# A change to a kernel

A Trainium2 kernel in raw Bass. Each change is traced through the code before it is run; then its result is given, and at the end why.

## The inputs

From the reference program:

~~~python
D_MODEL = 2048
BATCH = 1
SEQ = 256
DEPTH = 1
HEAD_DIM = 128
MOBA_HEADS = D_MODEL // (2 * HEAD_DIM)
MOBA_BLOCK = 256
MOBA_TOPK = 3
MOBA_Q_CHUNK = 64
DIFF_HEADS = D_MODEL // (4 * HEAD_DIM)
DIFF_V_DIM = 2 * HEAD_DIM
DIFF_Q_BLOCK = 128
ROT_DIM = HEAD_DIM // 4
ROPE_THETA = 500000.0
D_FF = 4 * D_MODEL
PLE_DIM = 256
NORM_EPS = 1e-6
MOBA_WIDTH = MOBA_HEADS * HEAD_DIM
DIFF_QK_WIDTH = DIFF_HEADS * 2 * HEAD_DIM
DIFF_V_WIDTH = DIFF_HEADS * DIFF_V_DIM
IN_WIDTH = 3 * MOBA_WIDTH + 2 * DIFF_QK_WIDTH + DIFF_V_WIDTH + 2 * D_MODEL
F32 = jnp.float32
D_MIX = D_MODEL
MLSTM_HEADS = 4
MLSTM_HEAD_DIM = (D_MIX // 2) // MLSTM_HEADS
MLSTM_WIDTH = MLSTM_HEADS * MLSTM_HEAD_DIM
MLSTM_CHUNK = 64
FOX_HEADS = 8
FOX_HEAD_DIM = (D_MIX - MLSTM_WIDTH) // FOX_HEADS
FOX_WIDTH = FOX_HEADS * FOX_HEAD_DIM
FOX_BLOCK = 128
D_FF_2 = ((8 * D_MODEL // 3 + 255) // 256) * 256
CONV_WIDTH = 3
EPS = 1e-6
IN_TOTAL = sum(IN_SIZES)
_drawn_inputs = setup_inputs
def setup_inputs(seed=0):
    out = dict(first_inputs(seed))
    for name, value in second_inputs(seed + 1).items():
        if name != "x":
            out[name + "_2"] = value
    return out
def setup_inputs(seed=0):
    import zlib
    import numpy as np
    out = dict(_drawn_inputs(seed))
    spreads = {}
    factors = {'diff_subln_g': 3.875,
     'g_mix_post': 4.005,
     'g_mlp_pre': 4.309,
     'g_mlp_post': 5.126,
     'g_ple_pre': 8.0,
     'g_ple_post': 5.414,
     'mix_norm_g_2': 6.448,
     'mlstm_out_g_2': 47.173,
     'fox_q_g_2': 8.0,
     'fox_k_g_2': 8.0,
     'ffn_norm_g_2': 6.694,
     'conv_b_2': 8.0,
     'ple_norm_g_2': 64.0,
     'p_2': 2.802,
     'w_ple_gate_2': 4.215,
     'w_ple_proj_2': 2.804}
    for name, (base, spread) in spreads.items():
        noise = np.random.default_rng([zlib.crc32(name.encode()), seed]).standard_normal(out[name].shape)
        drawn = base * np.exp(spread * noise) if base else spread * noise
        out[name] = __import__('jax').numpy.asarray(drawn.astype(out[name].dtype))
    for name, factor in factors.items():
        out[name] = (out[name] * factor).astype(out[name].dtype)
    return out
~~~

## The kernel

This version passes the check below. Parts that the changes do not touch are left out, as marked.

~~~python
from contextlib import ExitStack
import numpy as np
import concourse.bass as bass
from concourse import mybir
F32 = mybir.dt.float32
F32R = mybir.dt.float32r
ALU = mybir.AluOpType
ACT = mybir.ActivationFunctionType
P = 128
TOK = 256
DM = 2048
KT = DM // P
COL = 256
WIDE = 512
RING = 4
HALF = 4
LEAD = 3
# ... lines 18 to 24 left out
CONST_COLS = {}
def constants():
    parts, at = [], 0
# ... lines 28 to 64 left out
class At:
    def __init__(self, name, i=0, per_g=0, per_u=0, g=0, u=0, outer_turn=0, outer_units=0, outer_cross=0):
        self.g, self.u = G0[name] + g, U0[name] + u
        self.turn = i * (per_g // RING) + outer_turn
        self.units = i * per_u + outer_units
        self.cross = self.u - WIDE0[name]
        self.cross_units = i * per_u + outer_cross
    def halves(self, m):
        return 2 * self.g + m + 2 * RING * self.turn
    def unit(self, u):
        return self.u + u + self.units
    def crossed(self, u):
        return self.cross + u + self.cross_units
class Chain:
    def __init__(self, sem):
        self.sem, self.n, self.dyn = sem, 0, 0
    def step(self, ins):
        ins.then_inc(self.sem, 1)
# ... lines 83 to 109 left out
def two_blocks(nc, a, out):
# ... lines 111 to 113 left out
    def sem(name):
        return ctx.enter_context(nc.semaphore(name))
# ... lines 116 to 118 left out
    X1 = sb("X1", [P, KT, 2, TOK], F32R)
    X2 = sb("X2", [P, KT, 2, TOK], F32R)
    G = sb("G", [P, KT, TOK])
    E = sb("E", [P, KT, TOK])
# ... lines 123 to 129 left out
    gain_rows = sb("gain_rows", [P, 2, WIDE])
# ... lines 131 to 140 left out
    G_tok, E_tok = (b[:, :, :].rearrange("p k t -> p (k t)").rearrange("p (q d) -> p q d", q=2) for b in (G, E))
    t_tok = t[:, :, :, :].rearrange("p a b c -> p (a b c)").rearrange("p (q c) -> p q c", q=2)
# ... lines 143 to 151 left out
    G_MAX, G_FLOOR, G_DECAY = G[:, 0:4, :], G[:, 4:8, :], G[:, 8:16, :]
    def const(name, rows=P):
        lo, hi = CONST_COLS[name]
        return con[0:rows, lo:hi]
    ident, mask, mask_t, tri = (const(n) for n in ("ident", "mask", "mask_t", "tri_ones"))
# ... lines 157 to 160 left out
    pw = ctx.enter_context(nc.psum_tensor("pw", [P, 4, 512], F32))
# ... lines 162 to 168 left out
    def vec(name, k):
        c = col[name]
        return cols[:, bass.ds(c + k, 1)]
    raw_landed = [sem(f"raw_landed{k}") for k in range(RING)]
    const_landed, cols_landed, p_landed = (sem(n) for n in ("const_landed", "cols_landed", "p_landed"))
    first_half_landed, h_landed = [sem(f"first_half_landed{k}") for k in range(2)], sem("h_landed")
    x_landed = [sem(f"x_landed{c}") for c in range(4)]
    squares, x_squared = sem("squares"), sem("x_squared")
    x_sum_ready, col_turned = sem("x_sum_ready"), sem("col_turned")
    gain_row_landed, gain_used = [sem(f"gain_row_landed{k}") for k in range(2)], sem("gain_used")
    diag_ready, row_done, row_ready = sem("diag_ready"), sem("row_done"), sem("row_ready")
    gate_w_landed = sem("gate_w_landed")
    pair_used = sem("pair_used")
    hi_done, lo_done, half_used = sem("hi_done"), sem("lo_done"), sem("half_used")
    cross_done, evac_done = sem("cross_done"), sem("evac_done")
    x_turned, eps_ready, zeros_ready = sem("x_turned"), sem("eps_ready"), sem("zeros_ready")
# ... lines 185 to 192 stand in the diff
    scores_done, logits_done, exp_done, probs_ready = (sem(n) for n in ("scores_done", "logits_done", "exp_done", "probs_ready"))
    probs_turned, pt_ready, pv_done = sem("probs_turned"), sem("pt_ready"), sem("pv_done")
    o_raw, o_squares, o_sums, o_root, o_normed, o_hi, o_ready = (sem(n) for n in ("o_raw", "o_squares", "o_sums", "o_root", "o_normed", "o_hi", "o_ready"))
    sig_done, gated, ple_gated, out_ready = (sem(n) for n in ("sig_done", "gated", "ple_gated", "out_ready"))
    conv_done, hid_done, hid_hi, hid_ready = (sem(n) for n in ("conv_done", "hid_done", "hid_hi", "hid_ready"))
    max_rows_left, floor_rows_left, decay_rows_left = (sem(n) for n in ("max_rows_left", "floor_rows_left", "decay_rows_left"))
    max_rows_landed, floor_rows_landed, decay_rows_landed = (
        sem(n) for n in ("max_rows_landed", "floor_rows_landed", "decay_rows_landed"))
    gates, gate_split_hi, gate_split_lo = sem("gates"), sem("gate_split_hi"), sem("gate_split_lo")
    wt_arg, wt_done, pt_gated, den_done, den_abs = (sem(n) for n in ("wt_arg", "wt_done", "pt_gated", "den_done", "den_abs"))
    qk_squares, qk_root, qk_normed, qk_turned, q_ready, k_ready = (
        sem(n) for n in ("qk_squares", "qk_root", "qk_normed", "qk_turned", "q_ready", "k_ready"))
    out_landed = sem("out_landed")
    ple_left, ple_back = sem("ple_left"), sem("ple_back")
    act_steps, dve_steps, pool_steps = sem("act_steps"), sem("dve_steps"), sem("pool_steps")
    def plan(units):
        rows = []
        for u, (form, op, k0, counts) in enumerate(units):
            for q, n in enumerate(counts):
                rows.append((u, form, op, k0 + sum(counts[:q]), n, q == 0, q == len(counts) - 1))
        return rows
    full1 = ("features", X1, 0, (4, 4, 4, 4))
    tokens1 = ("tokens", X1, 0, (4, 4, 4, 4))
    wide1, wide2 = ("wide", X1, 0, 8 * (2,)), ("wide", X2, 0, 8 * (2,))
# ... lines 217 to 219 left out
    OUT1 = GATE = plan([wide1, wide1])
# ... lines 221 to 232 left out
    def _(sp):
# ... lines 234 to 241 left out
        def wide(at, g, w, col0, row0=0, rows=2048):
            for q in range(rows // 512):
                load(at, g + q, w[bass.ds(row0 + q * 512, 512), bass.ds(col0, WIDE)])
        def unit(at, g, w, col0, row0=0, rows=2048):
            step = rows // 2 if rows >= 1536 else rows
            for q in range(rows // step):
                load(at, g + q, w[bass.ds(row0 + q * step, step), bass.ds(col0, COL)])
# ... lines 249 to 351 left out
    def _(pool):
        steps = Chain(pool_steps)
        def gain_row(j, gain):
            pool.dma_start(gain_rows[:, j % 2, :], a[gain][0][(j % 4) * WIDE:(j % 4) * WIDE + WIDE].partition_broadcast(P)).then_inc(gain_row_landed[j % 2], 16)
# ... lines 356 to 372 left out
        for j in range(6, 12):
            pool.wait_ge(gain_used, j - 5)
# ... lines 375 to 395 left out
    def _(act):
        steps = Chain(act_steps)
        A = nc.scalar.activation
        def hi(at, m):
            k = 2 * at.g + m + LEAD
            if isinstance(at.turn, int) and k + 8 * at.turn in (0, 2):
                act.wait_ge(first_half_landed[k // 2], 16)
            else:
                act.wait_ge(raw_landed[(k // 2) % RING], 16 * (k // 2 // RING + 1) + 16 * at.turn)
            if not (isinstance(at.turn, int) and k + 8 * at.turn < RING):
                act.wait_ge(half_used, k - RING + 1 + 8 * at.turn)
            A(split[:, k % RING, :, 0, :], raw[:, (k // 2) % RING, HALF * (k % 2):HALF * (k % 2) + HALF, :], ACT.Copy).then_inc(hi_done, 1)
        def evac(at, m, u):
# ... lines 409 to 417 stand in the diff
                after(m)
        def gained_hi_tile(c, q):
            act.wait_ge(x_turned, TURNED3 + 2 * q + c + 1)
# ... lines 421 to 427 stand in the diff
        def row(r, bank, dst):
            act.wait_ge(row_done, r)
            A(dst, pw[:, bank, 0:TOK], ACT.Copy).then_inc(row_ready, 1)
        def square(k, c, tokens, tiles=(0, 1)):
            for q in tiles:
                if squared(k) or c or q:
                    act.wait_ge(squares, squared(k) + 2 * c + q)
                A(junk[:, :], tokens(q), ACT.Square, accum_out=norm_sq[:, k, q, c:c + 1]).then_inc(squares, 1)
        def square_h(k, c):
            square(k, c, lambda q: h[:, q, columns(c)])
        def gained_hi(e, c, gain):
            for pair in range(2):
                act.wait_ge(x_turned, turned(e) + 2 * c + pair + 1)
                for k in range(2):
                    kt = 4 * c + 2 * pair + k
                    ins = A(X1[:, kt, 0, :], pw[:, 2 * (c % 2) + pair, k * TOK:k * TOK + TOK], ACT.Copy, scale=vec(gain, kt))
                ins.then_inc(x1_hi, 1)
        act.wait_ge(eps_ready, 1)
        A(small[:, 62:63], eps_col, ACT.Sqrt)
        act.wait_ge(cols_landed, 16)
        for c in range(4):
            act.wait_ge(x_landed[c], 16)
            for kt in range(4 * c, 4 * c + 4):
                ins = A(X1[:, kt, 0, :], G[:, kt, :], ACT.Copy, scale=vec("g_mix_pre", kt))
                if kt % 2:
                    ins.then_inc(x1_hi, 1)
            if c < LEAD:
                hi(At("moba"), c - LEAD)
        def set_up_steps(m):
            if m < 2:
                for c in (2 * m, 2 * m + 1):
                    A(x_squares[c], G[:, 4 * c:4 * c + 4, :], ACT.Square).then_inc(x_squared, 1)
            if m == 5:
                act.wait_ge(sums_done, 1)
                A(rn[:, 0, :], pw[:, 0, 0:TOK], ACT.Sqrt, bias=eps_col, scale=1.0 / DM).then_inc(root_done, 1)
            if m == 9:
                act.wait_ge(lam_summed, 1)
                A(small[:, 22:24], pw[:, 1, 0:2], ACT.Exp).then_inc(lam_exps, 1)
# ... lines 466 to 472 left out
        def copy_pt(k, heads):
            for hh in range(heads):
                act.wait_ge(probs_turned, k + hh + 1)
                A(PT[:, hh, :], pw[:, hh, 0:384], ACT.Copy).then_inc(pt_ready, 1)
        def o_heads(k, tile):
            for hh in range(2):
                act.wait_ge(pv_done, k + hh + 1)
                A(X2[:, bass.ds(tile + hh, 1), 0, :], pw[:, 2 + hh, 0:TOK].unsqueeze(1), ACT.Copy).then_inc(o_hi, 1)
        def o_square(n):
            act.wait_ge(o_raw, n + 1)
            A(MX[:, 2:4, :], MX[:, 0:2, :], ACT.Square).then_inc(o_squares, 1)
        def o_norm(n):
            act.wait_ge(o_sums, n + 1)
            A(rn[:, 0, :], pw[:, 1, 0:TOK], ACT.Sqrt, bias=eps_col, scale=1.0 / 256).then_inc(o_root, 1)
        def o_pair(k, n, tile):
            act.wait_ge(o_normed, n + 1)
            A(X2[:, bass.ds(tile, 2), 0, :], MX[:, 0:2, :], ACT.Copy).then_inc(o_hi, 1)
        def gate_a(at, p):
            act.wait_ge(evac_done, at.unit(3) + 1)
            A(G[:, bass.ds(2 * p, 2), :], t[:, 1], ACT.Sigmoid).then_inc(sig_done, 1)
# ... lines 493 to 525 left out
        def branch(i):
            s = At("branch", i, 8, 6)
            def after(m):
# ... lines 529 to 533 left out
                if m in (3, 11):
                    n = m // 8
                    act.wait_ge(evac_done, s.unit(3 * n) + 1)
                    if not (isinstance(i, int) and i + n == 0):
                        act.wait_ge(gated, 2 * i + n)
                    A(sg[:, :, :], t[:, (s.u + 3 * n) % 2], ACT.Sigmoid).then_inc(sig_done, 1)
            each_half(s, BRANCH, after)
        def mix_hi(c):
            act.wait_ge(gated, 2 * c + 2)
            A(X1[:, 4 * c:4 * c + 4, 0, :], G[:, 4 * c:4 * c + 4, :], ACT.Copy).then_inc(x1_hi, 2)
# ... lines 544 to 547 left out
        def plain(name, rows, g=0, u=0, per=(4, 2), **outer):
# ... lines 549 to 551 left out
        def embed(k, operand):
            act.wait_ge(p_turned, k + 1)
            A(operand[:, :, 0, :], pw[:, 2, :].rearrange("p (a t) -> p a t", a=2), ACT.Copy).then_inc(p_hi, 1)
# ... lines 555 to 567 left out
        def proj_unit(at, u, g0):
# ... lines 569 to 572 left out
            act.wait_ge(evac_done, at.unit(u))
            s = (at.u + u) % 2
            A(E_tok[:, :, columns(u)], ps[:, 2 * s:2 * s + 2, :], ACT.Copy).then_inc(evac_done, 1)
# ... lines 576 to 587 left out
        def ffn1(b):
            first = isinstance(b, int) and b == 0
            outer = dict(outer_turn=b * 8, outer_units=b * 12, outer_cross=b * 8)
            def up(i):
                s = At("ffn1", i, 4, 2, **outer)
                def after(m):
# ... lines 594 to 606 left out
                    if m in ((5, 7) if first and isinstance(i, int) else (3, 7)):
# ... lines 608 to 610 left out
                        A(X2[:, bass.ds(4 * i + 2 * u, 2), 0, :], t[:, (s.u + u) % 2], ACT.Copy).then_inc(hid_hi, 1)
                each_half(s, TWO, after)
            def last_down(i):
                s = At("ffn1", i, 8, 2, g=16, u=8, **outer)
                def after(m):
                    if m % 8 == 7:
                        n = 2 * i + m // 8
                        act.wait_ge(evac_done, s.unit(m // 8) + 1)
                        square(3, n, lambda q: G_tok[:, q, columns(n)])
                each_half(s, DOWN, after)
            def end_by_tiles(s):
                last = lambda q: G_tok[:, q, columns(3)]
                for m in range(13):
                    hi(s, m)
                    if m == 7:
                        act.wait_ge(evac_done, s.unit(0) + 1)
                        square(3, 2, lambda q: G_tok[:, q, columns(2)])
                act.wait_ge(tile_summed, 1)
                square(3, 3, last, (0,))
                act.wait_ge(tile_sums, 1)
                A(norm_root[:, 3, 0:1], norm_ms[:, 3, 0:1], ACT.Sqrt, bias=eps_col, scale=1.0 / DM).then_inc(tile_root, 1)
                hi(s, 13)
# ... lines 633 to 641 stand in the diff
                up(0)
            loop(act, steps, 4, 0, up, start=int(first))
            if isinstance(b, int) and b == 3:
                last_down(0)
                end_by_tiles(At("ffn1", 1, 8, 2, g=16, u=8, **outer))
            else:
                loop(act, steps, 2, 0, plain("ffn1", DOWN, 16, 8, (8, 2), **outer))
        ffn1(0)
        act.wait_ge(gate_w_landed, 96)
        A(gate_split[:, :, 0, :], gate_w[:, :, :], ACT.Copy).then_inc(gate_split_hi, 1)
        loop(act, steps, 3, 0, ffn1, start=1)
        ffn1(3)
        def gate_unit(at, m, u, n, free, tokens_used):
            act.wait_ge(half_used, at.halves(m) + 1)
            act.wait_ge(evac_done, at.unit(u))
# ... lines 657 to 660 left out
            for q in range(2):
                ins = A(t_tok[:, q, :], ps[:, 2 * s + q, :], ACT.Sigmoid, scale=norm_col[:, k, q:q + 1])
# ... lines 663 to 665 left out
        def gate1(i):
            s = At("gate1", i, 8, 2)
            def after(m):
                if i == 0 and m == 0:
                    gained_hi_tile(0, 1)
                    gained_hi_tile(1, 1)
                if i == 0 and m == 1:
                    gained_hi(3, 2, "g_ple_pre")
# ... lines 674 to 676 left out
                if i == 0 and m == 3:
                    gained_hi(3, 3, "g_ple_pre")
# ... lines 679 to 683 left out
                if m % 8 == 7:
                    n = 2 * i + m // 8
                    if n == 0:
                        act.wait_ge(norm_done, 5)
                    gate_unit(s, m, m // 8, n, ple_gated, n).then_inc(evac_done, 1)
                    if n == 3:
                        hi(At("proj2"), 0)
                    act.wait_ge(ple_gated, n + 1)
# ... lines 692 to 698 stand in the diff
        s = At("proj2")
        proj_unit(s, 0, 2)
        proj_unit(s, 1, 2)
        hi(s, 1)
        gained_hi(4, 0, "mix_norm_g_2")
        proj_unit(s, 2, 2)
        hi(s, 2)
        proj_unit(s, 3, 2)
        gained_hi(4, 1, "mix_norm_g_2")
        hi(s, 3)
        gained_hi(4, 2, "mix_norm_g_2")
        def gate_step(k, out_, in_, func, **more):
            act.wait_ge(gates, k - 1)
            A(out_, in_, func, **more).then_inc(gates, 1)
        def gate_steps(m):
# ... lines 714 to 725 left out
            if m == 5:
                act.wait_ge(ple_left, 16 * 4)
                gate_step(2, GR[0:16, 0], pw[0:16, 0, TOK:512], ACT.Copy)
                gate_step(5, GR[0:16, 2], GR[0:16, 1], ACT.Abs)
                gate_step(6, GR[0:16, 2], GR[0:16, 2], ACT.Exp, scale=-1.0)
                gate_step(7, GR[0:16, 2], GR[0:16, 2], ACT.Ln, bias=1.0)
            if m == 6:
                gate_step(10, small[:, 0:32], pw[:, 1, 0:32], ACT.Copy)
            if m == 7:
                gate_step(12, GR[0:16, 4], pw[0:16, 2, 0:TOK], ACT.Copy)
# ... lines 736 to 738 left out
        def mlstm(i):
            s = At("mlstm", i, 8, 4)
            first = isinstance(i, int)
            def after(m):
# ... lines 743 to 746 left out
                if m == (12 if first else 5):
# ... lines 748 to 751 left out
                    A(PR[:, 0, TOK:384], PR[:, 0, TOK:384], ACT.Exp, bias=small[:, bass.ds(52 + i, 1)]).then_inc(wt_done, 1)
                if m == (14 if first else 13):
                    act.wait_ge(den_done, i + 1)
                    A(rn[:, 0, :], pw[:, 1, 0:TOK], ACT.Abs).then_inc(den_abs, 1)
                    o_square(i + 4)
                if m == 15:
                    act.wait_ge(evac_done, s.unit(3) + 1)
                    A(sg[:, :, :], t[:, (s.u + 3) % 2], ACT.Sigmoid).then_inc(sig_done, 1)
# ... lines 760 to 765 left out
        def fox(i):
            s = At("fox", i, 12, 6)
            def square_heads(r, b):
                act.wait_ge(evac_done, s.unit(3 * r + b) + 1)
# ... lines 770 to 776 left out
            def root_qk(q):
                act.wait_ge(qk_squares, 2 * q + 2)
                A(qk_norms, qk_sums, ACT.Sqrt, bias=eps_col, scale=1.0 / P).then_inc(qk_root, 1)
            def q_back(q):
                act.wait_ge(qk_turned, 2 * q + 1)
                A(QK[:, 0:2, :], pw[:, 0, :].rearrange("p (h t) -> p h t", h=2), ACT.Copy, scale=gq_scaled).then_inc(q_ready, 1)
# ... lines 783 to 825 left out
        def ffn2(name, b, pairs, k0):
            turn, units, cross_units = (b * 12, b * 20, b * 16) if name == "ffn2" else (0, 0, 0)
            def up(i):
                s = At(name, i, 4, 2, outer_turn=turn, outer_units=units, outer_cross=cross_units)
                def after(m):
# ... lines 831 to 842 left out
                    if m == 7:
                        act.wait_ge(hid_done, 32 + k0 + i + 1)
                        A(X2[:, bass.ds(2 * i, 2), 0, :], t[:, (s.u + 1) % 2], ACT.Copy).then_inc(hid_hi, 1)
# ... lines 846 to 883 left out
    def _(dve):
        steps = Chain(dve_steps)
        TT, STT = nc.vector.tensor_tensor, nc.vector.scalar_tensor_tensor
        def settled():
            dve.wait_ge(dve_steps, steps.done())
        def lo(at, m):
            k = 2 * at.g + m + LEAD
            dve.wait_ge(hi_done, k + 1 + 8 * at.turn)
            TT(split[:, k % RING, :, 1, :], raw[:, (k // 2) % RING, HALF * (k % 2):HALF * (k % 2) + HALF, :],
               split[:, k % RING, :, 0, :], ALU.subtract).then_inc(lo_done, 1)
# ... lines 894 to 897 left out
        def evac_normed(at, u, dst, norm=rn[:, 1, :]):
# ... lines 899 to 910 left out
        def evac_values(at, u, k):
            evac_tokens(at, u, k, V)
        def gained_lo(e, c, gain):
            for pair in range(2):
                dve.wait_ge(x1_hi, 8 * e + 2 * c + pair + 1)
                for k in range(2):
                    kt = 4 * c + 2 * pair + k
# ... lines 918 to 938 stand in the diff
            dve.wait_ge(squares, squared(k) + 8)
            nc.vector.tensor_reduce(norm_ms[:, k, :], norm_sq[:, k, :, :], mybir.AxisListType.X, ALU.add).then_inc(sums_done, 1)
        def norm_inverse(k):
            dve.wait_ge(root_done, k + 1)
            nc.vector.reciprocal(norm_col[:, k, :], norm_root[:, k, :]).then_inc(norm_done, 1)
            dve.wait_ge(norm_done, k + 1)
        def norm_diagonal(k):
            for q in range(2):
                ins = nc.vector.tensor_scalar(diag[:, q, :], ident, norm_col[:, k, q:q + 1], None, ALU.mult)
            ins.then_inc(diag_ready, 1)
        def add_normed(k, c, src):
            for q in range(2):
                ins = STT(h[:, q, columns(c)], src(q), norm_col[:, k, q:q + 1], h[:, q, columns(c)], ALU.mult, ALU.add)
            ins.then_inc(h_ready, 1)
        def add_normed_tile(c, q, done):
            STT(h[:, q, columns(c)], G_tok[:, q, columns(c)], norm_col[:, 3, q:q + 1], h[:, q, columns(c)], ALU.mult, ALU.add).then_inc(done, 1)
        def of_G(c):
            return lambda q: G_tok[:, q, columns(c)]
        def of_t(q):
            return t_tok[:, q, :]
        def gain_row(j):
            dve.wait_ge(gain_row_landed[j % 2], 16 * (j // 2 + 1))
            return over(gain_rows[:, j % 2, :], 2)
        def apply_gain(k, n, dst):
            row = gain_row(2 * k - 2 + n)
            dve.wait_ge(squares, squared(k) + 2 * n + 2)
            TT(dst, G_tok[:, :, columns(n)], row, ALU.mult).then_inc(gain_used, 1)
# ... lines 966 to 968 left out
        for c in range(4):
            for kt in range(4 * c, 4 * c + 4):
                if kt % 2 == 0:
                    dve.wait_ge(x1_hi, kt // 2 + 1)
                ins = STT(X1[:, kt, 1, :], G[:, kt, :], vec("g_mix_pre", kt), X1[:, kt, 0, :], ALU.mult, ALU.subtract)
                if kt % 2:
                    ins.then_inc(x1_ready, 1)
# ... lines 976 to 1034 left out
        def o_lo_heads(k, tile):
            for hh in range(2):
                dve.wait_ge(o_hi, k + hh + 1)
                TT(X2[:, bass.ds(tile + hh, 1), 1, :], pw[:, 2 + hh, 0:TOK].unsqueeze(1), X2[:, bass.ds(tile + hh, 1), 0, :], ALU.subtract).then_inc(o_ready, 1)
# ... lines 1039 to 1042 left out
        def o_lo_pair(k, tile):
            dve.wait_ge(o_hi, k + 1)
            TT(X2[:, bass.ds(tile, 2), 1, :], MX[:, 0:2, :], X2[:, bass.ds(tile, 2), 0, :], ALU.subtract).then_inc(o_ready, 1)
# ... lines 1046 to 1080 left out
        def diff(i):
            s = At("diff", i, 8, 4)
            def combine():
# ... lines 1084 to 1091 left out
                STT(PR[:, 0, P:384], PR[:, 1, P:384], small[:, 13:14], PR[:, 0, P:384], ALU.mult, ALU.add).then_inc(probs_ready, 1)
# ... lines 1093 to 1147 left out
        def mix_lo(c):
            dve.wait_ge(x1_hi, 8 + 2 * c + 2)
            TT(X1[:, 4 * c:4 * c + 4, 1, :], G[:, 4 * c:4 * c + 4, :], X1[:, 4 * c:4 * c + 4, 0, :], ALU.subtract).then_inc(x1_ready, 2)
# ... lines 1151 to 1154 left out
        def embed(k, operand):
            dve.wait_ge(p_hi, k + 1)
            TT(operand[:, :, 1, :], pw[:, 2, :].rearrange("p (a t) -> p a t", a=2), operand[:, :, 0, :], ALU.subtract).then_inc(p_ready, 1)
        def out1(i):
            s = At("out1", i, 8, 2)
            def after(m):
                if i == 0 and m == 2:
                    embed(0, X2[:, 12:14])
                if m % 8 == 7:
# ... lines 1164 to 1169 left out
                    TT(G_tok[:, :, columns(n)], wide_sums(s, m, m // 8), row, ALU.mult).then_inc(evac_done, 1)
# ... lines 1171 to 1188 left out
        def ffn1(b):
# ... lines 1190 to 1192 left out
            def up(i):
                s = At("ffn1", i, 4, 2, **outer)
                def after(m):
# ... lines 1196 to 1204 left out
                    if m in ((5, 7) if first and isinstance(i, int) else (3, 7)):
# ... lines 1206 to 1210 left out
                        STT(tile, tile, 0.0, tile, ALU.max, ALU.mult).then_inc(hid_done, 1)
                        dve.wait_ge(hid_hi, k + 1)
                        TT(X2[:, bass.ds(4 * i + 2 * u, 2), 1, :], tile, X2[:, bass.ds(4 * i + 2 * u, 2), 0, :], ALU.subtract).then_inc(hid_ready, 1)
                each_half(s, TWO, after)
            def down(i):
                s = At("ffn1", i, 8, 2, g=16, u=8, **outer)
                def after(m):
# ... lines 1218 to 1220 left out
                    if m % 8 == 7:
                        u = m // 8
                        dst = G_tok[:, :, columns(2 * i + u)]
                        if first:
                            nc.vector.tensor_copy(dst, wide_sums(s, m, u)).then_inc(evac_done, 1)
                        else:
                            dve.wait_ge(evac_done, s.unit(u))
                            TT(dst, dst, wide_sums(s, m, u), ALU.add).then_inc(evac_done, 1)
                each_half(s, DOWN, after)
            def end_by_tiles(s):
                bank = 2 * ((s.u + 1) % 2)
                cs = columns(3)
                for m in range(13):
                    lo(s, m)
                    if m in (1, 9):
                        n = 1 + m // 8
                        apply_gain(3, n, G_tok[:, :, columns(n)])
                    if m == 7:
                        dve.wait_ge(evac_done, s.unit(0))
                        TT(G_tok[:, :, columns(2)], G_tok[:, :, columns(2)], wide_sums(s, m, 0), ALU.add).then_inc(evac_done, 1)
                dve.wait_ge(evac_done, s.unit(1))
                dve.wait_ge(tile_made, 1)
                TT(G_tok[:, 0, cs], G_tok[:, 0, cs], ps[:, bank, :], ALU.add).then_inc(tile_summed, 1)
                dve.wait_ge(gain_row_landed[1], 16 * 4)
                dve.wait_ge(tile_summed, 1)
                steps.step(TT(t_tok[:, 0, :], G_tok[:, 0, cs], gain_rows[:, 1, :], ALU.mult))
                dve.wait_ge(squares, squared(3) + 7)
                nc.vector.tensor_reduce(norm_ms[:, 3, 0:1], norm_sq[:, 3, 0:1, :], mybir.AxisListType.X, ALU.add).then_inc(tile_sums, 1)
                dve.wait_ge(tile_root, 1)
                nc.vector.reciprocal(norm_col[:, 3, 0:1], norm_root[:, 3, 0:1]).then_inc(tile_norm, 1)
                dve.wait_ge(tile_norm, 1)
                add_normed_tile(0, 0, tile_h)
                lo(s, 13)
                add_normed_tile(1, 0, tile_h)
                gained_lo_tile(0, 0)
                dve.wait_ge(half_used, s.halves(15) + 1)
                TT(G_tok[:, 1, cs], G_tok[:, 1, cs], ps[:, bank + 1, :], ALU.add).then_inc(evac_done, 1)
                lo(s, 14)
                lo(s, 15)
# ... lines 1260 to 1272 stand in the diff
            if last:
                down(0)
                end_by_tiles(At("ffn1", 1, 8, 2, g=16, u=8, **outer))
            else:
                loop(dve, steps, 2, 0, down)
        ffn1(0)
        dve.wait_ge(gate_split_hi, 1)
        TT(gate_split[:, :, 1, :], gate_w[:, :, :], gate_split[:, :, 0, :], ALU.subtract).then_inc(gate_split_lo, 1)
        loop(dve, steps, 3, 8, ffn1, start=1)
        ffn1(3)
        def gate1(i):
            s = At("gate1", i, 8, 2)
            def after(m):
# ... lines 1286 to 1289 left out
                if i == 0 and m == 1:
                    gained_lo(3, 2, "g_ple_pre")
                    dve.wait_ge(gain_used, 4)
                    add_normed(3, 3, of_t)
                if i == 0 and m == 3:
                    gained_lo(3, 3, "g_ple_pre")
# ... lines 1296 to 1298 left out
                    norm_inverse(4)
                if i == 1 and m == 2:
                    embed(1, X2[:, 12:14])
                if m % 8 == 1 and (i or m > 7):
                    n = 2 * i + m // 8 - 1
                    apply_gain(5, n, G_tok[:, :, columns(n)])
                if m % 8 == 7:
# ... lines 1306 to 1312 stand in the diff
        norm_sum(5)
        dve.wait_ge(ple_gated, 4)
        apply_gain(5, 3, t_tok)
        norm_inverse(5)
        dve.wait_ge(gain_used, 8)
        s = At("proj2")
        add_normed(5, 0, of_G(0))
        add_normed(5, 1, of_G(1))
        gained_lo(4, 0, "mix_norm_g_2")
        lo(s, 1)
        add_normed(5, 2, of_G(2))
        gained_lo(4, 1, "mix_norm_g_2")
        lo(s, 2)
        add_normed(5, 3, of_t)
        gained_lo(4, 2, "mix_norm_g_2")
        lo(s, 3)
        def gate_steps(m):
# ... lines 1330 to 1335 left out
            if m == 5:
# ... lines 1337 to 1343 left out
                STT(GR[0:16, 3], GR[0:16, 1], 0.0, GR[0:16, 2], ALU.min, ALU.subtract).then_inc(gates, 1)
                for pad in pads:
                    steps.step(nc.vector.memset(pad[:, 0:P], 0.0))
            if m == 7:
                dve.wait_ge(gates, 12)
                TT(GR[0:4, 0], pw[0:4, 3, 0:TOK], GR[0:4, 4], ALU.subtract).then_inc(gates, 1)
# ... lines 1350 to 1357 left out
        def weights_argument(i):
# ... lines 1359 to 1363 left out
            TT(PR[:, 0, TOK:384], mask_t[:, TOK:384], row1, ALU.subtract).then_inc(wt_arg, 1)
        def mlstm(i):
            s = At("mlstm", i, 8, 4)
            first = isinstance(i, int)
            def after(m):
# ... lines 1369 to 1383 left out
                if m == (13 if first else 9):
                    dve.wait_ge(wt_done, i + 1)
                    dve.wait_ge(scores_done, 17 + i)
                    STT(PT[:, 0, :], pw[:, 2, 0:384], MLSTM_SCALE, PR[:, 0, :], ALU.mult, ALU.mult).then_inc(pt_gated, 1)
# ... lines 1388 to 1412 left out
        def fox(i):
            s = At("fox", i, 12, 6)
            def norm_qk(q):
# ... lines 1416 to 1418 left out
                for tile in range(4):
                    for hh in range(2):
                        n = 2 * tile + hh
                        cs = slice(hh * P, hh * P + P)
                        ins = nc.vector.tensor_scalar(MX[:, tile, cs], MX[:, tile, cs], qk_norms[:, n:n + 1], None, ALU.mult)
                ins.then_inc(qk_normed, 1)
            def k_back(q):
                dve.wait_ge(qk_turned, 2 * q + 2)
                nc.vector.tensor_scalar(QK[:, 2:4, :], pw[:, 1, :].rearrange("p (h t) -> p h t", h=2), vec("fox_k_g_2", 0), None, ALU.mult).then_inc(k_ready, 1)
            def decay(q):
                for hh in range(2):
                    rows = G_DECAY[:, 2 * q + hh, :]
# ... lines 1431 to 1468 left out
        def add_h(at, m, u, n):
            cs = columns(n)
            dve.wait_ge(evac_done, at.unit(u))
            TT(h[:, :, cs], h[:, :, cs], wide_sums(at, m, u), ALU.add).then_inc(evac_done, 1)
# ... lines 1473 to 1485 left out
        def ffn2(name, b, pairs, k0):
            turn, units, cross_units = (b * 12, b * 20, b * 16) if name == "ffn2" else (0, 0, 0)
            tile0 = b * 16 if name == "ffn2" else 32
            def up(i):
# ... lines 1490 to 1492 left out
                def after(m):
# ... lines 1494 to 1515 left out
                    if m == 7:
# ... lines 1517 to 1522 left out
                        TT(X2[:, bass.ds(2 * i, 2), 1, :], tile, X2[:, bass.ds(2 * i, 2), 0, :], ALU.subtract).then_inc(hid_ready, 1)
# ... lines 1524 to 1545 left out
        def gate2(i):
            s = At("gate2", i, 8, 2)
            def after(m):
# ... lines 1549 to 1556 left out
                if m % 8 == 7:
                    n = 2 * i + m // 8
                    for q in range(2):
# ... lines 1560 to 1565 left out
                        TT(h[:, q, columns(n)], h[:, q, columns(n)], t_tok[:, q, :], ALU.add).then_inc(out_ready, 1)
# ... lines 1567 to 1570 left out
    def _(pe):
        MM, T = nc.tensor.matmul, nc.tensor.transpose
# ... lines 1573 to 1576 left out
        def blocks(at, m, u, form, op, b0, tiles, first, last, tokens=(0, 1)):
# ... lines 1578 to 1599 left out
        def each_half(at, rows, ready=None, before=None, start=0):
            for m, (u, form, op, k0, per, first, last) in list(enumerate(rows))[start:]:
                if before:
                    before(m)
                if first:
                    unit_start(at, u)
                if ready:
                    ready(m, u, k0 + per)
                pe.wait_ge(lo_done, at.halves(m) + 1)
                blocks(at, m, u, form, op, 0, range(k0, k0 + per), first, last).then_inc(half_used, 1)
        def by_tiles(at, rows, m0, before):
            for q in range(2):
                for m in range(m0, m0 + 4):
                    u, form, op, k0, per, first, last = rows[m]
# ... lines 1614 to 1616 left out
                    if q == 0:
                        pe.wait_ge(lo_done, at.halves(m) + 1)
                    ins = blocks(at, m, u, form, op, 0, range(k0, k0 + per), first, last, (q,))
                    if q == 1:
                        ins.then_inc(half_used, 1)
                    elif m0 and m == m0 + 3:
                        ins.then_inc(tile_made, 1)
        def turn_tile(c, q):
            for k in range(4):
                kt = 4 * c + k
                ins = T(pw[:, 2 * c + q, k * P:k * P + P], h[:, q, kt * P:kt * P + P], ident)
            ins.then_inc(x_turned, 1)
        def x1_is(e):
            def ready(m, u, upto):
                if u == 0:
                    pe.wait_ge(x1_ready, 8 * e + upto // 2)
            return ready
        def turn(e, c):
            if c >= 2:
                pe.wait_ge(x1_ready, 8 * e + 2 * c - 2)
            for pair in range(2):
                for k in range(2):
                    kt = 4 * c + 2 * pair + k
                    for q in range(2):
                        ins = T(pw[:, 2 * (c % 2) + pair, k * TOK + q * P:k * TOK + q * P + P], h[:, q, kt * P:kt * P + P], ident)
# ... lines 1642 to 1651 left out
        def set_up_steps(m):
# ... lines 1653 to 1657 left out
            if m == 8:
                pe.wait_ge(row_ready, 1)
                for q in range(2):
                    ins = T(pw[:, 0, q * P:q * P + P], mix_rn[:, q * P:q * P + P], ident)
# ... lines 1662 to 1679 left out
        def weigh_heads(at, u, k):
            pe.wait_ge(evac_done, at.unit(u) + 1)
# ... lines 1682 to 1709 left out
        def diff(i):
            s = At("diff", i, 8, 4)
            def before(m):
# ... lines 1713 to 1718 left out
                if m == 15:
                    pe.wait_ge(evac_done, s.unit(2) + 1)
# ... lines 1721 to 1788 left out
                loop(pe, Chain(None), 2, 0, lambda i: each_half(At("ffn1", i, 8, 2, g=16, u=8, **outer), DOWN, hidden))
        def first_turn(m, q):
            if (m, q) == (3, 1):
                pe.wait_ge(tile_h, 1)
                turn_tile(0, 0)
        ffn1(0)
        loop(pe, Chain(None), 3, 0, ffn1, start=1)
        ffn1(3)
# ... lines 1797 to 1809 stand in the diff
        def last_turn(m):
            if m == 4:
                turn_normed(3, 1, 3)
        at = At("gate1")
        by_tiles(at, GATE, 0, gate1_turns)
        each_half(at, GATE, x1_is(3), last_turn, start=4)
        each_half(At("gate1", 1, 8, 2), GATE, x1_is(3), lambda m: embed(1) if m == 2 else None)
# ... lines 1817 to 1824 left out
        def gate_steps(m):
            if m in (1, 2):
                turn_normed(4, 2, m + 1)
            if m == 5:
                norm_row(2, 3)
                pe.wait_ge(gate_split_lo, 1)
                for kt in range(KT):
                    MM(pw[0:16, 0, :], gate_split[:, kt, 0, :], X1[:, kt], start=kt == 0, stop=False, skip_group_check=True)
                    ins = MM(pw[0:16, 0, 0:TOK], gate_split[:, kt, 1, :], X1[:, kt, 0, :], start=False, stop=kt == KT - 1, skip_group_check=True)
                ins.then_inc(gates, 1)
            if m == 7:
                pe.wait_ge(row_ready, 3)
                pe.wait_ge(gates, 8)
                for q in range(2):
                    ins = T(pw[:, 1, 16 * q:16 * q + 16], GR[0:16, 3, q * P:q * P + P], ident[0:16, 0:16])
                ins.then_inc(gates, 1)
            if m == 8:
# ... lines 1842 to 1844 left out
                MM(pw[0:4, 3, 0:TOK], ident[0:16, 12:16], GR[0:16, 1], start=True, stop=True).then_inc(gates, 1)
# ... lines 1846 to 1852 left out
        def mlstm(i):
            s = At("mlstm", i, 8, 4)
            first = isinstance(i, int)
            def before(m):
# ... lines 1857 to 1860 left out
                if m == (13 if first else 9):
                    pe.wait_ge(evac_done, s.unit(1) + 1)
# ... lines 1863 to 1867 left out
                if m == (15 if first else 13):
                    pe.wait_ge(pt_gated, i + 1)
                    pe.wait_ge(evac_done, s.unit(2) + 1)
# ... lines 1871 to 1975 left out
~~~

## The check

Each version is built for the chip and then run in the instruction-level simulator with its race detector on. The run must end, and the outputs must be finite and agree with the reference within bounds. A version can fail by a data race, a semaphore race, a deadlock, NaN or inf, wrong values, a read of memory that it has not written, or a refusal by the build. The simulator fills memory that was never written with NaN and refuses most reads of bytes that still belong to an earlier tile. The race detector takes semaphore waits and drains, with what follows from them, as order. Queue order serves between TensorE's matmuls and transposes, except in the row-tile case below; on another engine it does not order a compute instruction's write after an earlier compute instruction's read, whatever the distance. It also counts as data races, when nothing orders them, two engines on one PSUM bank and 32-partition quadrant, reads included; two matmuls from different row tiles of one tiling mode into one bank and quadrant; and two Pool instructions in which different Q7 cores both read or both write the same 16 partitions, the cores being counted from each operand's start partition. A wait on an engine's compute instruction covers its earlier compute instructions. Most reads of SBUF or PSUM bytes last written under another tensor's name are refused, padding included.

## Change 1, to the kernel above

~~~diff
--- before.py
+++ after.py
@@ -185,8 +185,8 @@
     p_turned, p_hi, p_ready = sem("p_turned"), sem("p_hi"), sem("p_ready")
     lam_parts, lam_summed, lam_exps = (sem(n) for n in ("lam_parts", "lam_summed", "lam_exps"))
     sums_done, root_done, norm_done = sem("sums_done"), sem("root_done"), sem("norm_done")
-    tile_made, tile_summed, tile_sums, tile_root, tile_norm, tile_h = (
-        sem(n) for n in ("tile_made", "tile_summed", "tile_sums", "tile_root", "tile_norm", "tile_h"))
+    tile_made, tile_summed, tile_sums, tile_root, tile_norm, tile_h, tile_hi, tile_lo = (
+        sem(n) for n in ("tile_made", "tile_summed", "tile_sums", "tile_root", "tile_norm", "tile_h", "tile_hi", "tile_lo"))
     h_ready = sem("h_ready")
     x1_hi, x1_ready = sem("x1_hi"), sem("x1_ready")
     rope_done = sem("rope_done")
@@ -409,9 +409,9 @@
             s = (at.u + u) % 2
             act.wait_ge(half_used, at.halves(m) + 1)
             A(cross[:, s], ps[:, 2 * s:2 * s + 2, TOK:512], ACT.Copy).then_inc(cross_done, 1)
-        def each_half(at, rows, after, final=False):
+        def each_half(at, rows, after, final=False, begun=0):
             for m, (u, form, _, _, _, _, last) in enumerate(rows):
-                if not (final and m + LEAD >= len(rows)):
+                if m >= begun and not (final and m + LEAD >= len(rows)):
                     hi(at, m)
                 if last and form != "wide":
                     evac(at, m, u)
@@ -421,7 +421,8 @@
             for k in range(4):
                 kt = 4 * c + k
                 ins = A(X1[:, kt, 0, q * P:q * P + P], pw[:, 2 * c + q, k * P:k * P + P], ACT.Copy, scale=vec("g_ple_pre", kt))
-            ins.then_inc(x1_hi, 1)
+                if k % 2:
+                    ins.then_inc(x1_hi if k == 3 else tile_hi, 1)
         def root(k):
             act.wait_ge(sums_done, k + 1)
             A(norm_root[:, k, :], norm_ms[:, k, :], ACT.Sqrt, bias=eps_col, scale=1.0 / DM).then_inc(root_done, 1)
@@ -633,9 +634,10 @@
                 hi(s, 14)
                 gained_hi_tile(0, 0)
                 hi(s, 15)
+                gained_hi_tile(1, 0)
                 act.wait_ge(evac_done, s.unit(1) + 1)
                 square(3, 3, last, (1,))
-                gained_hi_tile(1, 0)
+                hi(At("gate1"), 0)
                 act.wait_ge(sums_done, 4)
                 A(norm_root[:, 3, 1:2], norm_ms[:, 3, 1:2], ACT.Sqrt, bias=eps_col, scale=1.0 / DM).then_inc(root_done, 1)
             if first:
@@ -692,7 +694,7 @@
                     square(5, n, lambda q: G_tok[:, q, columns(n)])
                 if i == 1 and m == 2:
                     embed(1, X2[:, 12:14])
-            each_half(s, GATE, after)
+            each_half(s, GATE, after, begun=1 - i)
         gate1(0)
         gate1(1)
         root(5)
@@ -918,21 +920,24 @@
                     ins = STT(X1[:, kt, 1, :], pw[:, 2 * (c % 2) + pair, k * TOK:k * TOK + TOK], vec(gain, kt), X1[:, kt, 0, :], ALU.mult, ALU.subtract)
                 ins.then_inc(x1_ready, 1)
         def gained_lo_tile(c, q):
-            dve.wait_ge(x1_hi, 8 * 3 + 2 * q + c + 1)
+            dve.wait_ge(tile_hi, 2 * q + c + 1)
             for k in range(4):
+                if k == 2:
+                    dve.wait_ge(x1_hi, 8 * 3 + 2 * q + c + 1)
                 kt = 4 * c + k
                 ts = slice(q * P, q * P + P)
                 ins = STT(X1[:, kt, 1, ts], pw[:, 2 * c + q, k * P:k * P + P], vec("g_ple_pre", kt), X1[:, kt, 0, ts], ALU.mult, ALU.subtract)
-            ins.then_inc(x1_ready, 1)
+                if k % 2:
+                    ins.then_inc(x1_ready if k == 3 else tile_lo, 1)
         def wide_sums(at, m, u):
             dve.wait_ge(half_used, at.halves(m) + 1)
             s = (at.u + u) % 2
             return ps[:, 2 * s:2 * s + 2, :]
         def evaced(at, u):
             dve.wait_ge(evac_done, at.unit(u) + 1)
-        def each_half(at, rows, after, final=False):
+        def each_half(at, rows, after, final=False, begun=0):
             for m in range(len(rows)):
-                if not (final and m + LEAD >= len(rows)):
+                if m >= begun and not (final and m + LEAD >= len(rows)):
                     lo(at, m)
                 after(m)
         def norm_sum(k):
@@ -1260,13 +1265,14 @@
                 gained_lo_tile(1, 0)
                 dve.wait_ge(squares, squared(3) + 8)
                 nc.vector.tensor_reduce(norm_ms[:, 3, 1:2], norm_sq[:, 3, 1:2, :], mybir.AxisListType.X, ALU.add).then_inc(sums_done, 1)
-                dve.wait_ge(evac_done, s.unit(1) + 1)
-                TT(t_tok[:, 1, :], G_tok[:, 1, cs], gain_rows[:, 1, :], ALU.mult).then_inc(gain_used, 1)
+                lo(At("gate1"), 0)
                 dve.wait_ge(root_done, 4)
                 nc.vector.reciprocal(norm_col[:, 3, 1:2], norm_root[:, 3, 1:2]).then_inc(norm_done, 1)
                 dve.wait_ge(norm_done, 4)
                 add_normed_tile(0, 1, h_ready)
                 add_normed_tile(1, 1, h_ready)
+                dve.wait_ge(evac_done, s.unit(1) + 1)
+                TT(t_tok[:, 1, :], G_tok[:, 1, cs], gain_rows[:, 1, :], ALU.mult).then_inc(gain_used, 1)
             if first:
                 up(0)
             loop(dve, steps, 4, 2, up, start=int(first))
@@ -1306,7 +1312,7 @@
                     n = 2 * i + m // 8
                     dve.wait_ge(evac_done, s.unit(m // 8) + 1)
                     TT(G_tok[:, :, columns(n)], E_tok[:, :, columns(n)], t_tok, ALU.mult).then_inc(ple_gated, 1)
-            each_half(s, GATE, after)
+            each_half(s, GATE, after, begun=1 - i)
         gate1(0)
         gate1(1)
         lo(At("proj2"), 0)
@@ -1797,13 +1803,14 @@
         pe.wait_ge(tile_h, 2)
         turn_tile(1, 0)
         def gate1_turns(m, q):
-            if (m, q) == (3, 0):
+            if (m, q) == (0, 1):
                 pe.wait_ge(h_ready, 5)
                 turn_tile(0, 1)
-            if (m, q) == (0, 1):
                 pe.wait_ge(h_ready, 6)
                 turn_tile(1, 1)
             if m % 2 == 0:
+                pe.wait_ge(tile_lo, 2 * q + m // 2 + 1)
+            else:
                 pe.wait_ge(x1_ready, 8 * 3 + 2 * q + m // 2 + 1)
             if (m, q) == (2, 1):
                 turn_normed(3, 1, 2)
~~~

### Trace

1. The diff in order.
 - New semaphores `tile_hi` and `tile_lo`.
 - ACT and DVE `each_half` gain `begun`, which skips `hi`/`lo` for m below it.
 - ACT `gained_hi_tile` increments `tile_hi` after k=1 and `x1_hi` after k=3; it touches `pw` bank `2 * c + q` and X1 plane 0.
 - ACT `end_by_tiles` puts `gained_hi_tile(1, 0)` before the `evac_done` wait and adds `hi(At("gate1"), 0)`. ACT gate1 passes `begun=1 - i`.
 - DVE `gained_lo_tile` waits for `tile_hi` first and for `x1_hi` only at k=2, and increments `tile_lo` after k=1.
 - DVE `end_by_tiles` adds `lo(At("gate1"), 0)` and moves the `t_tok[:, 1, :]` product to the end. DVE gate1 passes `begun=1 - i`.
 - PE `gate1_turns` moves `turn_tile(0, 1)` from (3, 0) to (0, 1). Even m waits for `tile_lo`, odd m for `x1_ready`.

2. Counts of the new semaphores. Call order on ACT is (0,0), (1,0), (0,1), (1,1), each raising `tile_hi` by 1. DVE waits for `2 * q + c + 1`: 1, 2, 3, 4 in the same order. `tile_lo` rises in that order too. PE waits with q=0: m=0 for 1, m=2 for 2; with q=1: m=0 for 3, m=2 for 4. `x1_hi` still rises once per call, at k=3, so its values 25 to 28 are unchanged. The counts agree.

3. Does PE read X1 before it is made? GATE rows are `8 * (2,)`, so m=0 takes kt 0,1, m=1 takes 2,3, m=2 takes 4,5 and m=3 takes 6,7. `tile_lo` = 1 follows DVE's k=1 for c=0, and DVE had waited for ACT's k=1 through `tile_hi`. Both planes of kt 0 and 1 are therefore written. Odd m=1 waits for `x1_ready` 25, which covers k=2,3, and m=3 waits for 26. For q=1 the values are 27 and 28. Matmul operands are ordered.

4. What does the half-way signal do to the PSUM bank? `pw` is `[P, 4, 512]` F32, and 512 fp32 is one 2 KiB bank, so each second index is one bank. `turn_tile(c, q)` puts all four transposes into `pw[:, 2 * c + q, k * P:k * P + P]`, columns 0 to 511 of one bank. Take (0, 0), bank 0.
 - ACT: k=0 reads columns 0-127; k=1 reads 128-255 and increments `tile_hi` to 1; k=2 reads 256-383; k=3 reads 384-511 and increments `x1_hi` to 25.
 - DVE: `dve.wait_ge(tile_hi, 2 * q + c + 1)` is met at 1. It then reads `pw[:, 0, 0:128]` at k=0 and `pw[:, 0, 128:256]` at k=1. Only then comes `if k == 2: dve.wait_ge(x1_hi, ...)`.

 Is there any order between ACT's k=2 and k=3 reads and DVE's k=0 and k=1 reads? ACT issues k=2 and k=3 with no wait after k=1. DVE's wait covers ACT only up to k=1. The columns are disjoint, but the bank and all four quadrants are the same. The Trainium skill's PSUM page says any two engines on one bank and 32-partition quadrant collide, reads against reads included, even at disjoint columns. The check counts that as a data race.

5. Could an earlier DVE wait happen to cover ACT's k=3? Just before `gained_lo_tile(0, 0)` DVE runs `lo(s, 13)`, whose `hi_done` wait is for `hi(s, 13)`, ahead of ACT's `hi(s, 14)` and `gained_hi_tile(0, 0)`. `add_normed_tile(1, 0, tile_h)` has no wait. So DVE reaches the `tile_hi` wait knowing nothing of ACT's k=2 or k=3. No line closes it.

6. Did the earlier form have this exposure? It waited for `x1_hi` 25, incremented after k=3, so every ACT read of the bank was complete. The untiled `gained_hi` signals per pair, but each pair has its own bank `2 * (c % 2) + pair`, so signalling there is by whole bank. The split in the tile form divides one bank.

7. Do the other calls repeat it? Calls (0,1) and (1,1), on banks 1 and 3, have the same pattern. For (1,0), bank 2, DVE first waits for `half_used` at `s.halves(15) + 1` and runs `lo(s, 14)` and `lo(s, 15)`. The latter waits for ACT's `hi(s, 15)`, which still precedes `gained_hi_tile(1, 0)`, so that one is open too.

8. Does a deadlock come first? ACT's `gained_hi_tile(1, 0)` needs `turn_tile(1, 0)`, which needs `tile_h` 2. DVE gives that after `lo(s, 13)`, without needing anything later from ACT. ACT then waits for `evac_done`, raised by DVE after `half_used`, which is PE's work on halves already split.
 `hi(At("gate1"), 0)` has k = 2g+3 and waits for `half_used` 2g, meaning all of ffn1's halves. DVE's `lo` of it follows the `squares` wait, and ACT squares before that `hi`. ACT then waits for `sums_done` 4, which DVE raises before that `lo`. No cycle shows.

9. PE at (0, 1) waits for `h_ready` 5 and 6. The q=0 pass before it needs `lo_done` up to half 3, which is `lo(At("gate1"), 0)`, issued by DVE before the `h_ready` increments. It also needs `x1_ready` 26, from `gained_lo_tile(1, 0)`, which is earlier still. This advances.

10. `begun`: for i=0 it is 1 and skips only the half already done; for i=1 it is 0. No half is split twice or missed.

11. Reuse of `pw` by later turns. At (2, 1) `turn_normed(3, 1, 2)` takes banks 0 and 1. PE has passed `x1_ready` 27 at (1, 1), covering their last DVE reads. `turn(3, 3)` waits for 24+6-2 = 28, which covers banks 2 and 3. The body of `turn_normed` is left out, but `turn` shows that wait.

12. The moved `t_tok[:, 1, :]` product still precedes the `gain_used` 4 wait and `add_normed(3, 3, of_t)` at m=1. It comes after `evac_done`, so its input is final.

13. Weighing. Counts, operand coverage and progress hold. The half-tile signal lets VectorE read a PSUM bank while ScalarE is still reading the other half of it. That holds on every schedule as an unordered pair, first in `gained_lo_tile(0, 0)` at the end of `ffn1(3)`. Values would probably be right in a simulator without collisions, so the race detector is what should stop this version. The forecast is a data race on a PSUM bank.

Verdict before the run: it fails with a data race (chance of passing: 4 in 100).

### Result

The version failed with a data race.

~~~text
PsumBankConflict: PSUM bank conflict (core 0): DVE READ(pw) and the earlier Activation READ(pw) both use PSUM bank 4, partitions 0-31, and nothing orders them: the earlier instruction is Activation instruction #766 and engine DVE is only synchronized with Activation instructions through #764.
Prior Instruction I-2817 : ACT Activation out=[dt.float32r@X1_set+1536:[[8192, 128], [1, 128]]] in=[dt.float32@pw_set+384:[[2048, 128], [1, 128]], 0, dt.float32@cols_set+35:[[288, 128], [1, 1]], 0] func=ActivationFunctionType.Copy  update:S[x1_hi]++1
Current Instruction I-6150 : DVE TensorScalarPtr wait:S[tile_hi]>=1 out=[dt.float32r@X1_set+256:[[8192, 128], [1, 128]]] in=[dt.float32@pw_set:[[2048, 128], [1, 128]], dt.float32@cols_set+32:[[288, 128], [1, 1]], dt.float32r@X1_set:[[8192, 128], [1, 128]]] op0=AluOpType.mult reverse0=False op1=AluOpType.subtract reverse1=False apply_transpose=False is_tensor_scalar_addr=False is_scalar_tensor_tensor=True is_tensor_tensor_scan=False negate_second_output=False 
~~~

## Trying a fix

Step 4 found it: `I-2817`, #766, is ScalarE's k=3 read at `pw_set+384`; `I-6150` reads `pw_set`, and `tile_hi` 1 covers only #764. A repair must give each signalled half its own bank; changing the layout in all three helpers keeps the early signal and mends all four calls.

~~~diff
--- before.py
+++ after.py
@@ -421,5 +421,6 @@
             for k in range(4):
                 kt = 4 * c + k
-                ins = A(X1[:, kt, 0, q * P:q * P + P], pw[:, 2 * c + q, k * P:k * P + P], ACT.Copy, scale=vec("g_ple_pre", kt))
+                at = (2 * q + k % 2) * P
+                ins = A(X1[:, kt, 0, q * P:q * P + P], pw[:, 2 * c + k // 2, at:at + P], ACT.Copy, scale=vec("g_ple_pre", kt))
                 if k % 2:
                     ins.then_inc(x1_hi if k == 3 else tile_hi, 1)
@@ -927,5 +928,6 @@
                 kt = 4 * c + k
                 ts = slice(q * P, q * P + P)
-                ins = STT(X1[:, kt, 1, ts], pw[:, 2 * c + q, k * P:k * P + P], vec("g_ple_pre", kt), X1[:, kt, 0, ts], ALU.mult, ALU.subtract)
+                at = (2 * q + k % 2) * P
+                ins = STT(X1[:, kt, 1, ts], pw[:, 2 * c + k // 2, at:at + P], vec("g_ple_pre", kt), X1[:, kt, 0, ts], ALU.mult, ALU.subtract)
                 if k % 2:
                     ins.then_inc(x1_ready if k == 3 else tile_lo, 1)
@@ -1631,5 +1633,6 @@
             for k in range(4):
                 kt = 4 * c + k
-                ins = T(pw[:, 2 * c + q, k * P:k * P + P], h[:, q, kt * P:kt * P + P], ident)
+                at = (2 * q + k % 2) * P
+                ins = T(pw[:, 2 * c + k // 2, at:at + P], h[:, q, kt * P:kt * P + P], ident)
             ins.then_inc(x_turned, 1)
         def x1_is(e):
~~~

`tile_hi` now closes bank `2 * c` for that tile and `x1_hi` closes bank `2 * c + 1`. The new risk is bank reuse between token tiles: before (0, 1), TensorE has waited for `x1_ready` 26, which covers both first tiles. The first turns follow `tile_h`, which follows `tile_root`, so earlier bank readers are ordered. `x1_ready` 27 precedes the turn at (2, 1). Counts stay the same; left-out lines remain the main doubt. Chance of passing: 88 in 100.

The patched version passed the check.

The run confirms that the patched version passes the whole check; it was not run on a chip. The patch cures the fault and keeps the half-tile signal, and no wait was added. It gives up separate banks for the two token tiles: a second tile's transposes now need the first tile's reads of the same banks to be complete first, which `x1_ready` 25 and 26, waited for before them, cover. The try's "must" was too strong: waiting for `x1_hi` before VectorE's k=0 would order the reads too, but would give up the half-tile start. The three edits were run only together. No other printed place needs the mend, since `gained_hi` signals by whole bank.

## Why change 1 failed

The deciding rule is that two engines on one PSUM bank and quadrant need an order, reads included and at disjoint columns. It comes from the check's text and the Trainium skill's PSUM page. Before the change, `x1_hi` after k=3 alone released VectorE. A chip would be exposed if the reads coincide: the page measured `PSUM_COLLISION` for that pairing, mostly with wrong data.

The trace in hindsight. The forecast was right. Steps 4 and 5 decided it, and both hold: the first finds the open reads, the second rules out cover through `lo(s, 13)`. Step 7's calls (0,1) and (1,1), and step 2's order of them on VectorE, rest partly on left-out VectorE lines in gate1. Step 11 rests on the left-out body of `turn_normed`. The pass of the patched version settles for the check the doubts of steps 8, 9 and 12, since those waits and moved lines are unchanged. Step 13's remark that the values would probably be right is a guess that no run tested.

To carry over. When a semaphore is split so that a second engine starts part-way through a first engine's PSUM accesses, check that the accesses which the signal leaves open touch no bank and quadrant that the second engine uses, or that something else orders the two; disjoint columns of one bank and quadrant do not separate the engines.
